# A change to a kernel

A Trainium2 kernel in raw Bass. Each change is traced through the code before it is run; then its result is given, and at the end why.

## The inputs

From the reference program:

~~~python
D_MODEL = 1024
BATCH = 1
SEQ = 256
DEPTH = 2
GRID_W = 64
CTX_LEN = 256
ROPE_THETA = 10000.0
NORM_EPS = 1e-6
SUBLN_EPS = 1e-5
LN_EPS = 1e-5
Q_BLOCK = 128
A_GROUPS = 8
A_WIDTH = D_MODEL // 2
A_GROUP_DIM = A_WIDTH // A_GROUPS
A_CHUNK = 128
B_HEADS = 4
B_HEAD_DIM = 64
B_V_DIM = 2 * B_HEAD_DIM
B_WIDTH = B_HEADS * B_V_DIM
B_QK = B_HEADS * 2 * B_HEAD_DIM
EVEN_IN = 3 * A_WIDTH + 2 * B_QK + 2 * B_WIDTH
EVEN_MIX = A_WIDTH + B_WIDTH
EVEN_SPLITS = (A_WIDTH, 2 * A_WIDTH, 3 * A_WIDTH, 3 * A_WIDTH + B_QK,
               3 * A_WIDTH + 2 * B_QK, 3 * A_WIDTH + 2 * B_QK + B_WIDTH)
C_HEADS = 8
C_NOPE = 128
C_ROPE = 64
C_V = 128
C_Q_RANK = 256
C_KV_RANK = 128
C_WIDTH = C_HEADS * C_V
ODD_IN = C_Q_RANK + C_KV_RANK + C_ROPE + C_WIDTH
ODD_SPLITS = (C_Q_RANK, C_Q_RANK + C_KV_RANK, C_Q_RANK + C_KV_RANK + C_ROPE)
N_EVEN = (DEPTH + 1) // 2
N_ODD = DEPTH // 2
F32 = jnp.float32
GLA_HEADS = 4
GLA_VW = D_MODEL // 2
GLA_DV = GLA_VW // GLA_HEADS
GLA_LORA = 16
def setup_inputs(seed=0):
    out = dict(first_inputs(seed))
    for name, value in second_inputs(seed + 1).items():
        if name != "x":
            out[name + "_2"] = value
    return out
def setup_inputs(seed=0):
    import zlib
    import numpy as np
    out = dict(_drawn_inputs(seed))
    spreads = {}
    factors = {'norm_w': 4.775,
     'ada_b': 3.534,
     'a_bs': 7.172,
     'a_ln_w': 7.886,
     'a_ln_b': 8.0,
     'b_lq1': 4.838,
     'b_lk1': 2.781,
     'b_lq2': 200.0,
     'b_lk2': 4.395,
     'b_subln_w': 6.906,
     'c_q_norm_w': 8.0,
     'c_kv_norm_w': 8.0,
     'gla_a_b_2': 4.827,
     'gla_norm_g_2': 4.761,
     'rwkv_w2_2': 8.0,
     'rwkv_a0_2': 3.099,
     'rwkv_k_k_2': 3.323,
     'rwkv_lnx_g_2': 2.803,
     'rwkv_lnx_b_2': 4.949}
    for name, (base, spread) in spreads.items():
        noise = np.random.default_rng([zlib.crc32(name.encode()), seed]).standard_normal(out[name].shape)
        drawn = base * np.exp(spread * noise) if base else spread * noise
        out[name] = __import__('jax').numpy.asarray(drawn.astype(out[name].dtype))
    for name, factor in factors.items():
        out[name] = (out[name] * factor).astype(out[name].dtype)
    return out
~~~

## The kernel

This version passes the check below. Parts that the changes do not touch are left out, as marked.

~~~python
import math
from contextlib import ExitStack, contextmanager
import numpy as np
import concourse.bass as bass
from concourse import mybir
F32 = mybir.dt.float32
F32R = mybir.dt.float32r
BF16 = mybir.dt.bfloat16
U32 = mybir.dt.uint32
ALU = mybir.AluOpType
ACT = mybir.ActivationFunctionType
AX_X = mybir.AxisListType.X
P = 128
D = 1024
KC = D // P
T = 256
TC = 512
# ... lines 18 to 92 left out
        at[name] = (off, x.shape[1])
        off += x.shape[1]
    return np.concatenate(list(parts.values()), 1).astype(np.uint32), at
CONST, CONST_AT = constants()
MASK, MASK_AT = masks()
COLS = [("mix_g", 16), ("mix_b", 16), ("ffn_g", 16), ("ffn_b", 16), ("mu_rkv", 12), ("w0", 4), ("a0", 4), ("k_k", 4),
        ("k_a", 4), ("r_k", 4), ("gla_a_b", 2), ("norm_w", 16), ("ada_b", 48), ("final_w", 8), ("a_bs", 8), ("cond", 16)]
COL_AT, _o = {}, 0
for _n, _w in COLS:
    COL_AT[_n] = (_o, _w)
    _o += _w
NCOLS = _o
COLS2 = COL_AT["norm_w"][0]
# ... lines 106 to 112 left out
class Steps:
    def __init__(self, sem):
        self.sem, self.n = sem, 0
    def step(self, ins):
        ins.then_inc(self.sem, 1)
        self.n += 1
        return self.n
    def settle(self, eng, n=None):
        eng.wait_ge(self.sem, self.n if n is None else n)
# ... lines 122 to 126 left out
class Core:
# ... lines 128 to 134 left out
        self.bank = [ctx.enter_context(nc.psum_tensor(f"bank{b}", [P, BANK], F32)) for b in range(BANKS)]
# ... lines 136 to 139 left out
        self.hi = [self.sb(f"w_hi{i}", [P, PART], F32R) for i in range(PARTS)]
        self.lo = [self.sb(f"w_lo{i}", [P, PART], F32R) for i in range(PARTS)]
# ... lines 142 to 154 left out
    def sb(self, name, shape, dt=F32):
        self.made[name] = self.made.get(name, 0) + 1
        if self.made[name] > 1:
            name = f"{name}_{self.made[name]}"
        return self.ctx.enter_context(self.nc.sbuf_tensor(name, shape, dt))
    @contextmanager
    def room(self):
        outer = self.ctx
        with ExitStack() as self.ctx:
            yield
        self.ctx = outer
    def sem(self, name):
        return self.whole.enter_context(self.nc.semaphore(name))
    def col(self, name, i=0, n=1):
        o = COL_AT[name][0] + i
        return self.cols[:, o:o + n] if o < COLS2 else self.cols1[:, o - COLS2:o - COLS2 + n]
    def feed(self, sync, count):
# ... lines 172 to 182 left out
    def ask_root(self, dve, x, scale, eps, src=None):
        dve.tensor_scalar(x, x if src is None else src, scale, eps, ALU.mult, ALU.add).then_inc(self.radicand, 1)
# ... lines 185 to 188 left out
    def root(self, act, x):
        self.answered += 1
        act.wait_ge(self.radicand, self.answered)
        act.activation(x, x, ACT.Sqrt).then_inc(self.rooted, 1)
    def hum(self, pe, bank, n):
        x = self.ident[:, :].bitcast(BF16)
        for _ in range(n):
            pe.matmul(bank[:, :].rearrange("p (a b) -> p a b", a=2), x[:, 0:P], spread(x, 1, 2), start=True, stop=True)
    def begin(self):
        self.taken_before = self.taken
# ... lines 199 to 232 left out
class Split:
    def __init__(self, k, widths, ahead=False, between=None):
# ... lines 235 to 255 left out
    def high(self, act, h):
        k, b, g = self.k, self.slots[h // PARTS], self.h0 + h
        if h < self.done_before:
            return
        src, n = self.source(h)
        act.wait_ge(k.landed[b % SLOTS], 16 * (b // SLOTS + 1))
        if g >= PARTS:
            act.wait_ge(k.consumed, g - PARTS + 1)
        act.activation(k.hi[g % PARTS][:, 0:n], src, ACT.Copy).then_inc(k.hi_ready, 1)
    def low(self, eng, h):
        k, g = self.k, self.h0 + h
        if h < self.done_before:
            return
        src, n = self.source(h)
        eng.wait_ge(k.hi_ready, g + 1)
        eng.tensor_tensor(k.lo[g % PARTS][:, 0:n], src, k.hi[g % PARTS][:, 0:n].bitcast(F32), ALU.subtract).then_inc(k.lo_ready, 1)
# ... lines 272 to 281 left out
class Ahead:
# ... lines 283 to 285 left out
    def high(self, act):
        for h in range(PARTS):
            self.split.high(act, h)
    def low(self, pool):
        for h in range(PARTS):
            self.split.low(pool, h)
def project(k, x, tokens, widths, outs, store, owner, low_on="pool", norm=None, loads=(), beside=None, between=None):
    nc = k.nc
    n = len(widths)
    loaded = k.sem(f"loaded{k.taken}") if loads else None
    with nc.Block() as block:
# ... lines 297 to 343 left out
        def program(name, eng):
            act, low = name == "act", name == low_on
# ... lines 346 to 365 left out
        def _(act):
            program("act", act)
        @block.vector
        def _(dve):
            program("dve", dve)
        @block.gpsimd
        def _(pool):
            program("pool", pool)
        @block.sync
        def _(sync):
            for dst, src in loads:
                sync.dma_start(dst, src).then_inc(loaded, 16)
            k.feed(sync, n + (len(between.own) if between else 0))
            if loads:
                sync.wait_ge(loaded, 16 * len(loads))
def copy(kind, eng, dst, src, func=ACT.Copy):
# ... lines 382 to 384 left out
def plan_columns(k, w, c0, c1):
    for c in range(c0, c1, WB):
        n = min(WB, c1 - c)
# ... lines 388 to 394 stand in the diff
    loaded, k.x_loaded = k.sem("setup_loaded"), k.sem("x_loaded")
    with nc.Block() as block:
        k.begin()
        @block.sync
        def _(sync):
            sync.dma_start(k.cols[:, :], d["cols"][:, 0:COLS2]).then_inc(loaded, 16)
            sync.dma_start(k.cols1[:, :], d["cols"][:, COLS2:NCOLS]).then_inc(loaded, 16)
            k.feed(sync, 0)
        @block.scalar
        def _(act):
# ... lines 405 to 407 left out
            act.dma_start(k.ones[:, :], d["const"][:, o:o + P]).then_inc(loaded, 16)
# ... lines 409 to 411 left out
            act.dma_start(k.h[:, :, T:TC], d["ctxT"].rearrange("(k p) t -> p k t", p=P)).then_inc(k.x_loaded, 16)
# ... lines 413 to 415 left out
    k.dve.step(dve.scalar_tensor_tensor(out=scale, in0=scale, scalar=1.0, in1=spread(k.col("norm_w", 8 * layer, 8), 2, 2),
                                        op0=ALU.add, op1=ALU.mult))
FRONT = 8
# ... lines 419 to 438 left out
def turn_two(k, dve, q, bank, ready):
# ... lines 440 to 446 left out
    dve.scalar_tensor_tensor(out=scale, in0=scale, scalar=1.0, in1=spread(k.col("norm_w", 2 * q, 2), 2, 2),
                             op0=ALU.add, op1=ALU.mult).then_inc(ready, 1)
def modulation(k, rms):
    nc = k.nc
    rows = k.mod_rows[:, 0, :]
    ready = k.sem("cond_and_modulation_ready")
    with nc.Block() as block:
# ... lines 454 to 457 left out
        ahead = Ahead(k)
        folded = [k.dve.n + c + 1 for c in range(4)]
        @block.scalar
        def _(act):
            act.wait_ge(ready, 1)
            act.activation(k.padded[:, :, 30:32], k.col("cond", 0, 16).rearrange("p (k c) -> p k c", c=2), ACT.Silu).then_inc(ready, 1)
# ... lines 464 to 467 left out
            for q in range(3):
                act.wait_ge(ready, 3 + q)
# ... lines 470 to 473 left out
        def _(pe):
            pe.wait_ge(ready, 2)
# ... lines 476 to 490 left out
        def _(dve):
            S = k.dve
            dve.memset(k.padded[:, :, :], 0.0).then_inc(ready, 1)
# ... lines 494 to 501 left out
            for c in range(4):
                dve.wait_ge(rms.squared, 2 * c + 2)
# ... lines 504 to 527 left out
        def _(sync):
            k.feed(sync, FRONT)
# ... lines 530 to 549 left out
    def tensor(self, pe, b):
        k = self.k
        if b >= 3:
            pe.wait_ge(k.mod_kept, 4 + self.until[min(b, 13) - 2])
        for i, j in enumerate(self.at.get(b, ())):
            modulate(k, pe, self.slots[j], 30 - 2 * j, self.bank(b, i), True, True)
# ... lines 556 to 576 left out
            weigh_scale(k, dve, 1)
class RmsNorm:
    def __init__(self, k, layer, tokens, rstd, early, out=None, work=None):
# ... lines 580 to 587 stand in the diff
        if n == KC:
            pe.wait_ge(self.squared, c + 1)
        mm = pe.matmul(self.k.bank[7][:, 0:self.tokens], self.k.ones[:, :], self.work[:, c, 0:self.tokens], start=(c == 0), stop=(c == n - 1))
        if c == n - 1:
            mm.then_inc(self.summed, 1)
    def shift_chunk(self, act, c):
        k = self.k
        act.wait_ge(self.scaled, c + 1)
        for s in range(self.tokens // T):
            o = self.work[:, c, s * T:s * T + T]
            k.act.step(act.activation(o, o, ACT.Identity, bias=k.mod[:, self.layer, c, s:s + 1], scale=k.mod[:, self.layer, 8 + c, s:s + 1]))
        k.act.settle(act)
        act.activation(self.out[0][:, c, 0:self.tokens], self.work[:, c, 0:self.tokens], ACT.Copy).then_inc(self.rounded, 1)
    def low(self, dve, c):
        n = self.tokens
        dve.wait_ge(self.rounded, c + 1)
        dve.tensor_tensor(self.out[1][:, c, 0:n], self.work[:, c, 0:n], self.out[0][:, c, 0:n].bitcast(F32), ALU.subtract).then_inc(self.ready, 1)
    def scale(self, dve, c):
        n = self.tokens
        dve.tensor_tensor(self.work[:, c, 0:n], self.k.h[:, c, 0:n], self.rstd, ALU.mult).then_inc(self.scaled, 1)
    def stats(self, dve):
        k = self.k
# ... lines 610 to 616 stand in the diff
        k = self.k
        if self.early == "sums":
            k.root(act, self.rstd)
# ... lines 620 to 625 stand in the diff
            if c < KC:
                act.wait_ge(self.scaled, c + 1)
                x = self.work[:, c, 0:self.tokens]
                if self.layer is None:
                    k.act.step(act.activation(x, x, ACT.Copy, scale=k.col("final_w", c)))
                else:
                    for s in range(self.tokens // T):
                        o = self.work[:, c, s * T:s * T + T]
                        k.act.step(act.activation(o, o, ACT.Identity, bias=k.mod[:, self.layer, c, s:s + 1],
                                                  scale=k.mod[:, self.layer, 8 + c, s:s + 1]))
                done.append(k.act.n)
            if c >= 1:
                k.act.settle(act, done[c - 1])
                act.activation(self.out[0][:, c - 1, 0:self.tokens], self.work[:, c - 1, 0:self.tokens], ACT.Copy).then_inc(self.rounded, 1)
    def vector(self, dve):
        k, n = self.k, self.tokens
        hi, lo = self.out
        if self.early == "sums":
            self.stats(dve)
        if self.early == "scaled":
# ... lines 646 to 651 stand in the diff
            if c >= 2:
                dve.wait_ge(self.rounded, c - 1)
# ... lines 654 to 686 stand in the diff
        self.drained = [c["dve"] for c in counts]
    def tensor(self, pe, b):
        if b < KC // 2:
            return
        k, bank = self.k, self.k.bank[7][:, 0:self.rms.tokens]
        pe.wait_ge(self.added, KC - 3)
        pe.matmul(bank, k.ones[:, :], self.acc[:, :], start=True, stop=False)
        for j in range(2):
            pe.wait_ge(self.squared, KC - 1 + j)
            mm = pe.matmul(bank, k.ones[:, :], self.sq[:, j, :], start=False, stop=j == 1)
        mm.then_inc(self.rms.summed, 1)
    def scalar(self, act, b):
        k, n = self.k, self.rms.tokens
        act.wait_ge(k.dve.sem, self.steps + n // T * (b + 1))
        act.wait_ge(k.drained["dve"], self.drained[b])
# ... lines 702 to 708 stand in the diff
        dve.wait_ge(self.squared, 2 * b + 2)
        if b == 0:
            dve.tensor_tensor(self.acc[:, :], self.sq[:, 0, :], self.sq[:, 1, :], ALU.add).then_inc(self.added, 1)
        else:
            for j in range(2):
                dve.wait_ge(self.added, 2 * b - 1 + j)
                dve.tensor_tensor(self.acc[:, :], self.acc[:, :], self.sq[:, j, :], ALU.add).then_inc(self.added, 1)
    def gpsimd(self, pool, b):
        pass
class Totals:
# ... lines 719 to 722 left out
    def begin(self, counts, loaded, n_loaded):
        self.counts = counts
# ... lines 725 to 735 left out
    def scalar(self, act, b):
        pass
# ... lines 738 to 754 left out
def to_feature_major(k, jobs, name, project_next=False):
# ... lines 756 to 758 left out
    with nc.Block() as block:
        k.begin()
        ahead = Ahead(k) if project_next else None
# ... lines 762 to 778 left out
        def _(act):
            if ahead:
                ahead.high(act)
            for n in range(0, len(jobs), 1 if pairs else 2):
                fills.wait_full(act, n)
                if pairs:
                    act.activation(jobs[n][1][0], views(n), ACT.Copy).then_inc(highs, 1)
                else:
                    fills.drain(n, act.activation(jobs[n][1], views(n), ACT.Copy))
        @block.vector
        def _(dve):
            for n in range(0 if pairs else 1, len(jobs), 1 if pairs else 2):
                fills.wait_full(dve, n)
                if pairs:
                    dve.wait_ge(highs, n + 1)
                    fills.drain(n, dve.tensor_tensor(jobs[n][1][1], views(n), jobs[n][1][0].bitcast(F32), ALU.subtract))
                else:
                    fills.drain(n, dve.tensor_copy(jobs[n][1], views(n)))
        @block.gpsimd
        def _(pool):
            if ahead:
                ahead.low(pool)
        @block.sync
        def _(sync):
            k.feed(sync, 0)
# ... lines 804 to 826 left out
class SpatialGating:
    def __init__(self, k, proj, wsT, row, const, mix, lam, rms):
        self.rms = rms
# ... lines 830 to 833 left out
        self.stats = k.sb("stats", [P, 4, 6])
        self.mean = k.sb("mean", [P, 4, 2])
        self.rstd = k.sb("rstd", [P, 4])
        self.lsum = k.sb("lsum", [P, 2])
        self.normed, self.mixed, self.gated, self.lams = (k.sem(n) for n in ("v_normed", "v_mixed", "gated", "lambda_sums"))
    def begin(self, counts, loaded, n_loaded):
        self.counts, self.loaded, self.n_loaded = counts, loaded, n_loaded
# ... lines 841 to 854 left out
    def scalar(self, act, b):
        if b == 4:
            act.wait_ge(self.lams, 1)
            act.activation(self.lsum[:, :], self.lsum[:, :], ACT.Exp).then_inc(self.lams, 1)
            self.k.root(act, self.rstd[:, :])
# ... lines 860 to 883 left out
            ins = dve.tensor_tensor(o3[:, s, :, :], self.half(m, s), spread(self.k.col("a_bs", 4 * s, 4), 2, 64), ALU.add)
# ... lines 885 to 925 left out
def diff_attention(k, proj, qT, kT, row, nlam, mix):
# ... lines 927 to 932 left out
    sums = k.sb("sums", [P, 3, 2])
# ... lines 934 to 939 left out
    mixed, squared, finished = k.sem("attended"), k.sem("out_squared"), k.sem("finished")
# ... lines 941 to 1056 left out
        def _(pool):
            for m in range(TC // P):
                z = proj[:, m, 6 * A_W:6 * A_W + B_H * B_V].rearrange("p (h v) -> p h v", h=B_H)
                assert k.pool.step(pool.tensor_tensor(z, z, spread(row("subln_w"), 1, B_H), ALU.mult)) == weighted[m]
        @block.sync
        def _(sync):
            k.feed(sync, 0)
def attention(k, units, n_keys, scores_of, value_of, scale, bias_of, store, name):
# ... lines 1065 to 1070 left out
    sums = k.sb(f"sums_{name}", [P, 3])
# ... lines 1072 to 1074 left out
    bank = lambda u: k.bank[(0, 1, 6, 7)[u % 4]][:, 0:n_keys]
    with nc.Block() as block:
        k.begin()
        ahead = Ahead(k)
# ... lines 1079 to 1151 left out
        def _(pool):
            ahead.low(pool)
        @block.sync
        def _(sync):
            k.feed(sync, 0)
# ... lines 1157 to 1175 left out
        def _(pe):
            k.hum(pe, k.bank[0], 34)
        @block.gpsimd
        def _(pool):
            for m in range(4):
                kr = ckv[:, m, C_KV:C_KV + C_R]
                if m < 2:
                    rope_axial(pool, k, kr, const("axcos")[:, m * 64:m * 64 + 64], const("axsin")[:, m * 64:m * 64 + 64],
                               1, pooltmp[:, :])
                    k.pool.settle(pool)
                k.pool.step(pool.tensor_copy(ckv[:, m, C_KV + C_R:C_KV + 2 * C_R], kr))
# ... lines 1187 to 1202 left out
        def _(act):
            k.root(act, ss[:, 0:2])
            k.root(act, ss[:, 2:6])
        @block.sync
        def _(sync):
            k.feed(sync, 0)
# ... lines 1209 to 1258 left out
        def _(act):
            for n in range(0, len(jobs), 2):
                dst, src = piece(n)
                fills.wait_full(act, n)
                fills.drain(n, act.activation(dst, src, ACT.Copy))
        @block.vector
        def _(dve):
            for n in range(1, len(jobs), 2):
                dst, src = piece(n)
                fills.wait_full(dve, n)
                fills.drain(n, dve.tensor_copy(dst, src))
        @block.sync
        def _(sync):
            k.feed(sync, 3)
# ... lines 1273 to 1281 left out
        def _(pe):
            k.hum(pe, k.bank[0], 26)
        @block.gpsimd
        def _(pool):
            rotate(pool, k.pool, 0)
        @block.vector
        def _(dve):
            rotate(dve, k.dve, 1)
        @block.sync
        def _(sync):
            k.feed(sync, 0)
# ... lines 1293 to 1298 left out
        def _(sync):
            k.feed(sync, 0)
        @block.scalar
        def _(act):
            for dst, src in pairs:
                act.dma_start(dst, src).then_inc(loaded, 16)
            act.wait_ge(loaded, 16 * len(pairs))
def first_block(k):
    nc, d = k.nc, k.d
    h = k.h
    def residual(layer):
# ... lines 1310 to 1318 left out
    with k.room():
# ... lines 1320 to 1325 left out
        loads = [(rows[:, :], d["rows"][0:ROW_AT["gla_g"][0]].partition_broadcast(P)), (consts[:, :], d["const"][:, o:o + 256]), (wsT[:, :, :], d["a_wsT"])]
        nlam = k.sb("nlam", [P, 16])[:, 0:1]
        rstd = k.sb("rms_rstd", [P, TC])
# ... lines 1329 to 1357 left out
        with k.room():
# ... lines 1359 to 1389 left out
            def store(dve, unit, bank):
# ... lines 1391 to 1396 left out
                k.dve.settle(dve)
                return dve.tensor_tensor(mixT[1][:, hd, t], gated, mixT[0][:, hd, t].bitcast(F32), ALU.subtract)
            with k.room():
# ... lines 1400 to 1411 stand in the diff
        self.y = k.y
        self.work, self.mean, self.rstd = work[:, 0:KC, :], work[:, KC, :], work[:, KC + 1, :]
        if not k.norms:
            k.ln_sems = [k.sem(s) for s in ("ln_summed", "ln_centred", "ln_squared", "ln_scaled", "ln_rounded", "ln_ready")]
        self.summed, self.centred, self.squared, self.scaled, self.rounded, self.ready = k.ln_sems
        self.before, self.chunks = k.norms, KC * k.norms
        self.hum = 24
        k.norms += 1
    def tensor(self, pe):
        k = self.k
        for c in range(KC):
            pe.wait_ge(self.squared, self.chunks + c + 1)
            mm = pe.matmul(k.bank[7][:, 0:T], k.ones[:, :], self.work[:, c, :], start=(c == 0), stop=(c == KC - 1))
        mm.then_inc(self.summed, 1)
    def squares(self, act):
        for c in range(KC):
            act.wait_ge(self.centred, self.chunks + c + 1)
            act.activation(self.work[:, c, :], self.y[:, c, :], ACT.Square).then_inc(self.squared, 1)
    def scalar(self, act):
# ... lines 1431 to 1433 left out
        for c in range(KC + 1):
            if c < KC:
                act.wait_ge(self.scaled, self.chunks + c + 1)
                x = self.work[:, c, :]
                done.append(k.act.step(act.activation(x, x, ACT.Identity, bias=k.col(self.b[0], self.b[1] + c), scale=k.col(self.g[0], self.g[1] + c))))
            if c >= 1:
                k.act.settle(act, done[c - 1])
                act.activation(k.xh[:, c - 1, :], self.work[:, c - 1, :], ACT.Copy).then_inc(self.rounded, 1)
    def final(self, act):
        k = self.k
        k.root(act, self.rstd)
        for c in range(KC):
            act.wait_ge(self.scaled, self.chunks + c + 1)
            x = self.work[:, c, :]
            act.activation(x, x, ACT.Identity, bias=k.col(self.b[0], self.b[1] + c), scale=k.col(self.g[0], self.g[1] + c)).then_inc(self.rounded, 1)
    def vector(self, dve, final=False):
        k, S = self.k, self.k.dve
        dve.wait_ge(self.totalled, 1)
        S.step(dve.tensor_scalar(self.mean, k.bank[6][:, 0:T], 1.0 / D, None, ALU.mult))
        S.settle(dve)
        for c in range(KC):
            dve.tensor_tensor(self.y[:, c, :], self.y[:, c, :], self.mean, ALU.subtract).then_inc(self.centred, 1)
# ... lines 1456 to 1458 left out
        for c in range(KC + 2):
            if c < KC:
                dve.tensor_tensor(self.work[:, c, :], self.y[:, c, :], self.rstd, ALU.mult).then_inc(self.scaled, 1)
            if c >= 2 and not final:
                dve.wait_ge(self.rounded, self.chunks + c - 1)
                dve.tensor_tensor(k.xl[:, c - 2, :], self.work[:, c - 2, :], k.xh[:, c - 2, :].bitcast(F32), ALU.subtract).then_inc(self.ready, 1)
    def wait_chunk(self, pe, c):
        pe.wait_ge(self.ready, self.chunks + c + 1)
# ... lines 1467 to 1469 left out
    RECURRENT_AT[_n] = _at
def recurrent_columns():
    seen = dict(RECURRENT_AT)
# ... lines 1473 to 1479 stand in the diff
    def store(kind, eng, blk, i, bank):
        name = RECURRENT[blk][0]
        both = bank[:, :].rearrange("p (a t) -> p a t", a=2)
# ... lines 1483 to 1487 left out
        if name == "raw":
            for f in (2 * blk - 4, 2 * blk - 3):
                x = bank[:, (f % 2) * T:(f % 2) * T + T]
                k.act.step(eng.activation(b["raw"][:, f, :], x, ACT.Copy, scale=b["rest"][:, f:f + 1]))
                last = eng.activation(b["shift"][:, f, :], x, ACT.Copy, scale=k.col("mu_rkv", f))
                if f % 2 == 0:
                    k.act.step(last)
            return last
        if name in ("gq", "gk"):
# ... lines 1497 to 1503 stand in the diff
        self.shifted, self.lora, self.low, self.gates, self.logs, self.scans, self.cums, self.exps, self.norm_sq, self.norm_sum, self.norm_inv = (
            k.sem(n) for n in ("shifted_inputs", "lora_ready", "low_rank_done", "gates_ready", "gla_logs", "gla_scans", "decay_sums",
                               "exps", "kk_squared", "kk_summed", "kk_inverted"))
    def begin(self, counts, loaded, n_loaded):
        self.counts, self.loaded, self.n_loaded = counts, loaded, n_loaded
    def tensor(self, pe, blk):
        k, b = self.k, self.b
        half = lambda bank, f: k.bank[bank][:, (f % 2) * T:(f % 2) * T + T]
        if blk == 3:
# ... lines 1513 to 1515 left out
            for rows, banks in ((slice(0, 32), (2, 3)), (slice(32, 64), (6, 7))):
                for f in range(4):
                    mm = pe.matmul(half(banks[f // 2], f), b["wa2"][rows, f * P:f * P + P], b["wa"][rows, :], start=True, stop=True)
                mm.then_inc(self.low, 1)
        if blk == 4:
# ... lines 1521 to 1524 left out
            mm.then_inc(self.low, 1)
# ... lines 1526 to 1528 left out
            mm.then_inc(self.low, 1)
# ... lines 1530 to 1540 left out
    def scalar(self, act, blk):
# ... lines 1542 to 1548 left out
        if blk == 2:
            for n, (name, bias, banks) in enumerate((("la", "w0", (2, 3)), ("a", "a0", (6, 7)))):
                act.wait_ge(self.low, n + 1)
                for f in range(4):
                    act.activation(b[name][:, f, :], half(banks[f // 2], f), ACT.Sigmoid, bias=k.col(bias, f)).then_inc(self.gates, 1)
        if blk == 3:
            act.wait_ge(self.low, 4)
# ... lines 1556 to 1562 left out
        if blk == 5:
# ... lines 1564 to 1569 left out
            for f in range(4):
                act.activation(b["shift"][:, f, :], b["a"][:, f, :], ACT.Identity, bias=b["rest"][:, 12 + f:13 + f],
                               scale=k.col("k_a", f)).then_inc(self.gates, 1)
        if blk == 6:
            act.wait_ge(self.scans, 1)
            act.activation(A(b["gdec"]), A(b["gla"]), ACT.Exp, scale=1.0 / G_TAU).then_inc(self.exps, 1)
            act.activation(A(b["gneg"]), A(b["gla"]), ACT.Exp, scale=-1.0 / G_TAU).then_inc(self.exps, 1)
# ... lines 1577 to 1606 left out
        if blk in (3, 5, 7, 9):
# ... lines 1608 to 1623 left out
            do(dve.tensor_tensor(A(gz), pair(2), spread(k.col("gla_a_b", 0, 2), 2, T), ALU.add))
# ... lines 1625 to 1697 left out
        def _(pool):
            pool.memset(b["Z"][:, :, :], 0.0).then_inc(filled, 1)
            for name in ("LT", "MakT", "MrkT", "AT", "S"):
                pool.memset(b[name][:, :, :], 0.0).then_inc(filled, 1)
            k.pool.step(pool.memset(k.ones, 1.0))
            k.pool.settle(pool)
        @block.scalar
        def _(act):
            for name in ("XT", "X"):
                for c in range(2):
                    r = slice(CH * c, CH * c + CH)
                    act.activation(b[name][r, :, :], spread(k.ident[r, r], 1, 16), ACT.Copy).then_inc(copied, 1)
            act.wait_ge(filled, 1)
            zeros = b["Z"].rearrange("p a b -> p (a b)")[:, 0:P]
            act.activation(b["MrbT"][:, :, :], spread(zeros, 1, 16), ACT.Copy).then_inc(copied, 1)
# ... lines 1713 to 1737 left out
        def _(sync):
            k.feed(sync, 0)
# ... lines 1740 to 1787 left out
        def _(act):
            for n, (name, i, g) in enumerate(jobs):
                if name in on_act:
                    fills.wait_full(act, n)
                    dst, src = {"W": (W[:, 8 * g:8 * g + 8, :], view(n)), "MV": (b["MV"][:, g, :], fills.bank(n)[:, :]),
                                "bonus": (b["bonus"][:, :], fills.bank(n)[:, 0:16])}[name]
                    fills.drain(n, act.activation(dst, src, ACT.Copy))
        @block.vector
        def _(dve):
            for n, (name, i, g) in enumerate(jobs):
                if name in ("X", "XT"):
                    which = f"join{levels[i]}" if name == "X" else f"joinT{levels[i]}"
                    fills.wait_full(dve, n)
                    fills.drain(n, dve.copy_predicated(b[name][:, 8 * g:8 * g + 8, :], spread(mask(which), 1, 8), view(n)))
# ... lines 1802 to 1818 left out
        def _(sync):
            sync.dma_start(*rows).then_inc(rows_loaded, 16)
            k.feed(sync, 0)
            sync.wait_ge(rows_loaded, 16)
# ... lines 1823 to 1825 left out
        self.stats, self.mean = k.small_f32[:, 2304:2328], k.small_f32[:, 2328:2344]
        self.squares, self.centred = k.sem("out_squares"), k.sem("out_centred_inverted")
# ... lines 1828 to 1847 left out
def recurrences(k, b, sums):
# ... lines 1849 to 1857 left out
    with nc.Block() as block:
# ... lines 1859 to 1940 left out
        def _(act):
            for c in range(T // CH):
                m, r = c // 2, slice(64 * (c % 2), 64 * (c % 2) + 64)
                act.wait_ge(outs, 2 * c + 1)
                for q in range(2):
                    act.activation(parity(b["go"][r, m, :], q, G_V), by_head(k.bank[(4, 7)[q]][r, 0:256], G_V), ACT.Copy).then_inc(outs_out, 1)
                act.wait_ge(s2, c + 1)
                act.wait_ge(s1_out, 1)
                act.activation(U[r, :], k.bank[1][r, :], ACT.Copy).then_inc(s2_out, 1)
# ... lines 1950 to 1955 left out
                for q in range(2):
                    act.activation(parity(b["y"][r, m, :], q, 64), by_head(k.bank[(2, 6)[q]][r, 0:256], 64), ACT.Copy).then_inc(outs_out, 1)
        @block.sync
        def _(sync):
            k.feed(sync, 0)
def recurrent_finish(k, b, sums, mix):
    nc = k.nc
    go, y, stats = b["go"], b["y"], sums.stats
    gated = [k.pool.n + 1, k.pool.n + 2]
    with nc.Block() as block:
        k.begin()
        @block.tensor
        def _(pe):
            pe.wait_ge(sums.centred, 3)
            k.hum(pe, k.bank[0], 16)
        @block.scalar
        def _(act):
# ... lines 1973 to 1975 left out
            act.wait_ge(sums.centred, 3)
# ... lines 1977 to 1982 left out
        def _(dve):
            S = k.dve
            sums.centre(dve, 1)
            dve.wait_ge(sums.squares, 9)
# ... lines 1987 to 1989 left out
            dve.tensor_scalar(stats[:, 8:24], stats[:, 8:24], 1.0 / 64, 64e-5, ALU.mult, ALU.add).then_inc(k.radicand, 1)
            k.asked += 1
            dve.wait_ge(k.rooted, k.asked)
            dve.reciprocal(stats, stats).then_inc(sums.centred, 1)
            dve.wait_ge(sums.centred, 3)
# ... lines 1995 to 2001 left out
        def _(pool):
            for m in range(2):
                assert k.pool.step(pool.tensor_tensor(mix[:, m, 0:512], go[:, m, :], b["gg"][:, m, :], ALU.mult)) == gated[m]
        @block.sync
        def _(sync):
            k.feed(sync, 0)
def to_residual(k):
    def update(dve, n, bank):
        y, xh, xl = k.y[:, n:n + 2, :], k.xh[:, n:n + 2, :].bitcast(F32), k.xl[:, n:n + 2, :].bitcast(F32)
        if n == 0:
            k.dve.step(dve.tensor_tensor(y, xh, xl, ALU.add))
        k.dve.settle(dve)
# ... lines 2014 to 2020 stand in the diff
        flat, o = host.rearrange("p a b -> p (a b)"), 0
        for name, n in names:
            b[name] = flat[:, o:o + n * T].rearrange("p (a b) -> p a b", a=n)
            o += n * T
        assert o <= flat.shape[1]
    with k.room():
        b = {}
        cpart = k.sb("cpart", [P, 32 + 2 + T])
        b["rest"], b["rsel"] = k.sb("rest_of_one", [P, 16]), k.sb("rk_heads", [P, 4, 2])
        b["headrow"], b["inv8"] = k.sb("headrow", [8, 4 * P]), k.sb("kk_norms", [8, T])
# ... lines 2031 to 2039 left out
        with k.room():
            for n, f in (("gdec", 2), ("dec", 4), ("gqi", 2), ("at", 4), ("rt", 4), ("rk", 4)):
                b[n] = k.sb(n, [P, f, T])
            matrices = k.sb("matrices", [P, 6 * 16, P])
# ... lines 2044 to 2049 left out
            with k.room():
                for n, f in (("gko", 2), ("gki", 2), ("bt", 4)):
                    b[n] = k.sb(n, [P, f, T])
                b["kt"] = k.small_f32[:, 0:4 * T].rearrange("p (f t) -> p f t", f=4)
                lay(matrices[:, :, :], [("raw", 12), ("shift", 12), ("gla", 2), ("gout", 2),
                                        ("a", 4), ("cum", 4), ("neg", 4), ("kk", 4), ("k2", 4)])
                lay(b["AT"][:, :, :], [("la", 4)])
                lay(states[:, :, :], [("gneg", 2)])
                lay(b["gkoT"][:, :, :], [("lshift", 2)])
                lay(mix[:, :, :], [("t1", 4), ("t2", 2), ("gz", 2)])
                lay(b["btT"][:, :, :], [("gq", 2), ("gk", 2)])
# ... lines 2061 to 2067 stand in the diff
                                          (b["mu_lora"][0:64, 0:1], d["mu_lora"][0:64, :]), (b["mu_lora"][0:96, 1:2], d["mu_lora"][64:160, :])], Preparation(k, b, const))
                jobs = []
                for m in range(2):
                    t = slice(m * P, m * P + P)
# ... lines 2072 to 2075 left out
                lay(matrices[:, :, :], [(n, 8 if n in whole else 4) for n in packed + whole + rowed])
# ... lines 2077 to 2085 left out
            with k.room():
                sums = OutputSums(k, b)
# ... lines 2088 to 2111 left out
def rotate_halves(eng, S, x, heads, cos, sin, tmp, done):
# ... lines 2113 to 2121 left out
    eng.tensor_tensor(x5[:, :, :, 0, :], x5[:, :, :, 0, :], t5[:, :, :, 1, :], ALU.subtract).then_inc(done, 1)
    eng.tensor_tensor(x5[:, :, :, 1, :], x5[:, :, :, 1, :], t5[:, :, :, 0, :], ALU.add).then_inc(done, 1)
class KeySelection:
    def __init__(self, k, b, const, norm, work):
        self.k, self.b, self.const, self.norm = k, b, const, norm
# ... lines 2127 to 2132 left out
    def begin(self, counts, loaded, n_loaded):
        self.counts, self.loaded, self.n_loaded = counts, loaded, n_loaded
# ... lines 2135 to 2234 left out
        for _ in range(TOPK // 8):
# ... lines 2236 to 2242 left out
        S.step(dve.scalar_tensor_tensor(out=bias[:, :, :], in0=score[:, :, :], scalar=10 * NEG, in1=const("causal"), op0=ALU.is_lt, op1=ALU.mult))
# ... lines 2244 to 2251 left out
        if blk in (1, 2):
# ... lines 2253 to 2282 left out
def sparse_attention(k, b, mixT):
# ... lines 2284 to 2290 left out
    sums = k.sb("sums_sparse", [P, 3, 2])
    scored, maxed, exped, normed, turned, turned_out, mixed, rounded, stored = (
# ... lines 2293 to 2301 left out
    with nc.Block() as block:
        k.begin()
        ahead = Ahead(k)
# ... lines 2305 to 2356 left out
        def _(dve):
            S = k.dve
            for u in range(N + 3):
                if u < N:
                    m, h = pairs[u]
                    p2, low = both(prob[:, u % 3, :], u), mx[:, u % 3, :]
# ... lines 2363 to 2383 left out
        def _(pool):
            ahead.low(pool)
        @block.sync
        def _(sync):
            k.feed(sync, 0)
def sparse_layer(k, totalled):
    d = k.d
    with k.room():
        b = {}
        mixT = k.sb("mixT3_hi", [P, S_H, T], F32R), k.sb("mixT3_lo", [P, S_H, T], F32R)
        with k.room():
# ... lines 2395 to 2406 left out
            with k.room():
                work = k.sb("ln_work", [P, KC + 2, T])
# ... lines 2409 to 2426 left out
SMALL = 32 * T
# ... lines 2428 to 2436 left out
class Peer:
    def __init__(self, k, layer, hidden, qT, keys, iota):
        self.k, self.layer, self.hidden, self.qT, self.keys = k, layer, hidden, qT, keys
# ... lines 2440 to 2451 left out
        self.sums = self.scratch(16).rearrange("p (m n) -> p m n", m=2)
# ... lines 2453 to 2458 left out
        def small(*shape):
# ... lines 2460 to 2480 left out
    def begin(self):
        k = self.k
        k.begin()
        self.b0, self.h0 = k.taken, k.nparts
        assert k.fed == self.b0 + SLOTS, "the ring is full of the first slots"
        k.taken += 2 * STREAM
        k.nparts += 2 * STREAM * PARTS
        k.free_at += [(k.lo_ready, self.h0 + PARTS * (b + 1)) for b in range(2 * STREAM)]
    def high(self, act, r, s, q):
        k = self.k
        slot = (self.b0 + s) % SLOTS
        if q == 0:
            act.wait_ge(k.landed[slot], r * 16 + 16 * ((self.b0 + s) // SLOTS + 1))
        act.wait_ge(k.consumed, r * (ROUND * PARTS) + (self.h0 + s * PARTS + q - PARTS + 1))
        act.activation(k.hi[q][:, :], k.ring[slot][:, q * PART:q * PART + PART], ACT.Copy).then_inc(k.hi_ready, 1)
    def low(self, eng, r, s, q):
        k = self.k
        slot = (self.b0 + s) % SLOTS
        eng.wait_ge(k.hi_ready, r * (ROUND * PARTS) + (self.h0 + s * PARTS + q + 1))
        eng.tensor_tensor(k.lo[q][:, :], k.ring[slot][:, q * PART:q * PART + PART], k.hi[q][:, :].bitcast(F32),
                          ALU.subtract).then_inc(k.lo_ready, 1)
# ... lines 2502 to 2828 left out
    def gpsimd(self, pool):
# ... lines 2830 to 2834 left out
        pool.memset(self.k.ones, 1.0).then_inc(self.ones_ready, 1)
    def load_slot(self, sync, side, r, s, j):
# ... lines 2837 to 2839 left out
        sync.dma_start(k.ring[slot][:, :].rearrange("p (j n) -> p j n", j=PAIR), peer_source(k, self.layer, side, j)).then_inc(k.landed[slot], 16)
# ... lines 2841 to 2857 left out
        norm = LayerNorm(k, ("mix_g", 8 * layer), ("mix_b", 8 * layer), f"mix{layer}", view(HALF_J, KC + 2), totalled)
# ... lines 2859 to 2863 left out
            def _(pe):
                peer.tensor(pe)
            @block.scalar
            def _(act):
                peer.scalar(act)
            @block.vector
            def _(dve):
                peer.vector(dve)
            @block.gpsimd
            def _(pool):
                peer.gpsimd(pool)
            @block.sync
            def _(sync):
                peer.sync(sync)
    return peer.totalled
def plan_peer(k, layer):
    plan_columns(k, k.d["peer_w_q_2"][layer], 0, D)
    for side in ("u", "v"):
        k.plan += [(peer_source(k, layer, side, PAIR * s), SLOT) for s in range(STREAM)]
def plan_second(k):
# ... lines 2884 to 2887 left out
    plan_peer(k, 0)
    q, kv, qi, kw, end = (0, S_H * S_D, S_H * S_D + 2 * S_D, S_H * S_D + 2 * S_D + I_H * I_D, S_H * S_D + 2 * S_D + (I_H + 1) * I_D + I_H)
    for c0, c1 in ((kw, end), (qi, kw), (kv, qi), (q, kv)):
# ... lines 2891 to 2903 stand in the diff
    norm = LayerNorm(k, ("ffn_g", 8), ("ffn_b", 8), "ffn1", k.sb("ln_work", [P, KC + 2, T]), totalled)
    stored = k.sem("out_stored")
    with nc.Block() as block:
        k.begin()
        @block.tensor
        def _(pe):
            norm.tensor(pe)
        @block.scalar
        def _(act):
            norm.squares(act)
            norm.final(act)
        @block.vector
        def _(dve):
            norm.vector(dve, final=True)
        @block.sync
        def _(sync):
            for c in range(0, KC, 2):
                sync.wait_ge(norm.rounded, norm.chunks + c + 2)
                sync.dma_start(out.rearrange("(k p) t -> p k t", p=P)[:, c:c + 2, :], norm.work[:, c:c + 2, :]).then_inc(stored, 16)
            sync.wait_ge(stored, 16 * (KC // 2))
def plan_weights(k):
    d = k.d
    ada = [(0, WB * (q + g)) for q in range(4) for g in (0, 4)] + [(layer, WB * j) for layer in range(2) for j in range(12)][FRONT:]
    for layer, c0 in ada[0:FRONT]:
        plan_columns(k, d["ada_w"][layer], c0, c0 + WB)
    late = Deferred(k)
    for b in range(14):
        plan_columns(k, d["even_w_in"], WB * b, WB * b + WB)
        for j in late.at.get(b, ()):
            layer, c0 = ada[FRONT + j]
# ... lines 2934 to 2942 left out
    plan_second(k)
def program(nc, d, out):
    with ExitStack() as ctx:
# ... lines 2946 to 2956 stand in the diff
def columns(v):
    return np.asarray(v).reshape(-1, P).T
def lay_out(inputs):
# ... lines 2960 to 2967 left out
    cond = np.stack([columns(f["c"][0]), columns(f["c_ctx"])], -1).reshape(P, 16)
# ... lines 2969 to 2994 left out
~~~

## The check

Each version is built for the chip and then run in the instruction-level simulator with its race detector on. The run must end, and the outputs must be finite and agree with the reference within bounds. A version can fail by a data race, a semaphore race, a deadlock, NaN or inf, wrong values, a read of memory that it has not written, or a refusal by the build. The simulator fills memory that was never written with NaN and refuses most reads of bytes that still belong to an earlier tile. The race detector takes semaphore waits and drains, with what follows from them, as order. Queue order serves between TensorE's matmuls and transposes, except in the row-tile case below; on another engine it does not order a compute instruction's write after an earlier compute instruction's read, whatever the distance. It also counts as data races, when nothing orders them, two engines on one PSUM bank and 32-partition quadrant, reads included; two matmuls from different row tiles of one tiling mode into one bank and quadrant; and two Pool instructions in which different Q7 cores both read or both write the same 16 partitions, the cores being counted from each operand's start partition. A wait on an engine's compute instruction covers its earlier compute instructions. Most reads of SBUF or PSUM bytes last written under another tensor's name are refused, padding included.

## Change 1, to the kernel above

~~~diff
--- before.py
+++ after.py
@@ -388,7 +388,7 @@
         k.plan.append((w.rearrange("(k p) n -> p k n", p=P)[:, :, c:c + n], KC * n))
 def setup(k):
     nc, d = k.nc, k.d
-    k.h = k.sb("residual", [P, KC, TC])
+    k.h = k.small_f32.rearrange("p (c t) -> p c t", c=KC)
     k.ones = k.sb("ones", [P, P])
     k.cols1 = k.sb("cols1", [P, NCOLS - COLS2])
     k.modsel = k.sb("modsel", [P, 32])
@@ -580,8 +580,9 @@
         self.k, self.layer, self.tokens, self.out, self.work, self.early = k, layer, tokens, out, work, early
         self.squared, self.summed, self.scaled, self.rounded, self.ready = (
             k.sem(f"{s}_{layer}") for s in ("squared", "summed", "scaled", "rounded", "normed"))
-        self.rstd = rstd[:, 0:tokens]
-        self.hum = {0: 8, 1: 48, None: 54}[layer]
+        self.rstd = rstd if rstd is None else rstd[:, 0:tokens]
+        self.hum = {0: 8, 1: 48, None: 20}[layer]
+        self.residual = [k.h[:, c, 0:tokens] for c in range(KC)]
     def square(self, act, c):
         act.activation(self.work[:, c, 0:self.tokens], self.k.h[:, c, 0:self.tokens], ACT.Square).then_inc(self.squared, 1)
     def sum(self, pe, c, n=KC):
@@ -610,7 +611,8 @@
         dve.wait_ge(self.summed, 1)
         k.ask_root(dve, self.rstd, 1.0 / D, 1e-6, k.bank[7][:, 0:self.tokens])
     def squares(self, act):
-        pass
+        if self.early == "late":
+            self.k.root(act, self.rstd)
     def tensor(self, pe):
         pass
     def scalar(self, act):
@@ -620,6 +622,11 @@
         if self.early == "scaled":
             for c in (6, 7):
                 self.shift_chunk(act, c)
+            return
+        if self.early == "late":
+            for c in range(KC):
+                act.wait_ge(self.scaled, c + 1)
+                act.activation(self.out[0][:, c, :], self.work[:, c, :], ACT.Copy).then_inc(self.rounded, 1)
             return
         done = []
         for c in range(KC + 1):
@@ -646,6 +653,16 @@
             for c in range(4, KC):
                 self.low(dve, c)
             return
+        if self.early == "late":
+            self.stats(dve)
+            for c in range(KC + 1):
+                if c < KC:
+                    dve.scalar_tensor_tensor(out=self.work[:, c, :], in0=self.residual[c], scalar=k.col("final_w", c), in1=self.rstd,
+                                             op0=ALU.mult, op1=ALU.mult).then_inc(self.scaled, 1)
+                if c >= 1:
+                    dve.wait_ge(self.rounded, c)
+                    dve.tensor_tensor(lo[:, c - 1, :], self.work[:, c - 1, :], hi[:, c - 1, :].bitcast(F32), ALU.subtract).then_inc(self.ready, 1)
+            return
         for c in range(KC + 2):
             if c < KC:
                 self.scale(dve, c)
@@ -654,33 +671,12 @@
                 dve.tensor_tensor(lo[:, c - 2, 0:n], self.work[:, c - 2, 0:n], hi[:, c - 2, 0:n].bitcast(F32), ALU.subtract).then_inc(self.ready, 1)
     def wait_chunk(self, pe, c):
         pe.wait_ge(self.ready, c + 1)
-def alone(k, norm):
-    with k.nc.Block() as block:
-        k.begin()
-        ahead = Ahead(k)
-        @block.tensor
-        def _(pe):
-            norm.tensor(pe)
-            k.hum(pe, k.bank[0], norm.hum)
-        @block.gpsimd
-        def _(pool):
-            ahead.low(pool)
-        @block.scalar
-        def _(act):
-            norm.squares(act)
-            ahead.high(act)
-            norm.scalar(act)
-        @block.vector
-        def _(dve):
-            norm.vector(dve)
-        @block.sync
-        def _(sync):
-            k.feed(sync, 0)
 class EarlySquares:
     def __init__(self, k, rms, name):
         self.k, self.rms = k, rms
         n = rms.tokens
         self.sq, self.acc = k.sb(f"sq_{name}", [P, 2, n]), k.sb(f"sq_acc_{name}", [P, n])
+        self.warm = k.sb(f"root_table_{name}", [P, 1])
         self.squared, self.added = k.sem(f"chunks_squared_{name}"), k.sem(f"squares_added_{name}")
     def begin(self, counts, loaded, n_loaded):
         self.steps = self.k.dve.n
@@ -702,7 +698,9 @@
         if b:
             act.wait_ge(self.added, 2 * b - 1)
         for j in range(2):
-            act.activation(self.sq[:, j, :], k.h[:, 2 * b + j, 0:n], ACT.Square).then_inc(self.squared, 1)
+            act.activation(self.sq[:, j, :], self.rms.residual[2 * b + j], ACT.Square).then_inc(self.squared, 1)
+        if self.rms.layer is None and b == KC // 2 - 1:
+            k.act.step(act.activation(self.warm[:, :], k.ones[:, 0:1], ACT.Sqrt))
     def vector(self, dve, b):
         if b == KC // 2 - 1:
             return
@@ -1400,12 +1398,10 @@
                 attention(k, [(m, hd) for m in range(2) for hd in range(C_H)], TC, scores_of,
                           lambda unit, c: v[:, c, unit[1] * C_V:unit[1] * C_V + C_V],
                           (C_N + C_R) ** -0.5, None, store, "odd")
-            rms = RmsNorm(k, None, T, rstd, "sums", (k.xh, k.xl))
+            rms = RmsNorm(k, None, T, None, "late", (k.xh, k.xl))
             with k.room():
                 project_out(k, mixT, T, residual(1), "odd", EarlySquares(k, rms, "odd"))
-        with k.room():
-            rms.work = k.sb("normed2", [P, KC, T])
-            alone(k, rms)
+    return rms
 class LayerNorm:
     def __init__(self, k, g, b, name, work, totalled):
         self.k, self.g, self.b, self.totalled = k, g, b, totalled
@@ -1473,7 +1469,7 @@
     for name, n in RECURRENT:
         yield seen[name], seen[name] + n
         seen[name] += n
-def recurrent_project(k, b, loads, beside):
+def recurrent_project(k, b, norm, loads, beside):
     whole = [("feature", [(0, P), (P, 2 * P)])]
     kinds = {"lora": [("feature", [(64, 160), (0, 64)])], "gal": [("feature", [(0, G_LORA)])], "raw": whole, "gq": whole, "gk": whole,
              "gv": [("token", 0), ("token", 1)], "gg": [("token", 0), ("token", 1)]}
@@ -1497,7 +1493,7 @@
             return copy(kind, eng, b[name], both)
         return copy(kind, eng, b[name][:, i, (blk % 2) * WB:(blk % 2) * WB + WB], bank[:, 0:WB], ACT.Silu if name == "gg" else ACT.Copy)
     project(k, (k.xh, k.xl), T, [n for _, n in RECURRENT], lambda blk: kinds[RECURRENT[blk][0]], store,
-            lambda blk, i: "dve" if blk < 2 else "act", loads=loads, beside=beside)
+            lambda blk, i: "dve" if blk < 2 else "act", norm=norm, loads=loads, beside=beside)
 class Preparation:
     def __init__(self, k, b, const):
         self.k, self.b, self.const = k, b, const
@@ -2014,7 +2010,7 @@
         return dve.scalar_tensor_tensor(out=y, in0=y, scalar=DN_ALPHA, in1=bank[:, :].rearrange("p (c t) -> p c t", c=2),
                                         op0=ALU.mult, op1=ALU.add)
     return update
-def recurrent_layer(k):
+def recurrent_layer(k, rms):
     d = k.d
     c = lambda name: d["const"][:, CONST_AT[name][0]:CONST_AT[name][0] + CONST_AT[name][1]]
     def lay(host, names):
@@ -2061,7 +2057,9 @@
                 lay(b["ktT"][:, :, :], [("gal", 1), ("wa", 1), ("gl", 1)])
                 for n, rows_ in (("gal", G_LORA), ("wa", 64), ("gl", 96)):
                     b[n] = b[n][0:rows_, 0, :]
-                recurrent_project(k, b, [(cpart[:, 0:32], c("headsel8")), (b["headrow"][:, :], c("headrow")[0:8, :]),
+                rms.work = matrices.rearrange("p a b -> p (a b)")[:, 32 * T:40 * T].rearrange("p (c t) -> p c t", c=KC)
+                rms.rstd = b["gneg"][:, 0, :]
+                recurrent_project(k, b, rms, [(cpart[:, 0:32], c("headsel8")), (b["headrow"][:, :], c("headrow")[0:8, :]),
                                           (cpart[:, 32:34], c("headsel")), (cpart[:, 34:34 + T], c("within")),
                                           (masks_sb[:, :], d["mask"]), (b["gla_w2"][:, :], d["gla_a_w2_2"]),
                                           (b["wa2"][0:32, :], d["rwkv_w2_2"]), (b["wa2"][32:64, :], d["rwkv_a2_2"]), (b["g2"][:, :], d["rwkv_g2_2"]),
@@ -2891,13 +2889,11 @@
         plan_columns(k, d["odd_w_in_2"], c0, c1)
     plan_columns(k, d["odd_w_out_2"], 0, D)
     plan_peer(k, 1)
-def second_block(k, out):
+def second_block(k, rms, out):
     nc = k.nc
-    k.small = k.sb("small", [P, SMALL], BF16)
-    k.small_f32 = k.small.bitcast(F32)
     k.y = k.small_f32[:, 0:KC * T].rearrange("p (c t) -> p c t", c=KC)
     k.ones = k.small_f32[:, SMALL // 2 - P:SMALL // 2]
-    totalled = recurrent_layer(k)
+    totalled = recurrent_layer(k, rms)
     totalled = peer_layer(k, 0, totalled)
     totalled = sparse_layer(k, totalled)
     totalled = peer_layer(k, 1, totalled)
@@ -2946,11 +2942,13 @@
         k = Core(nc, ctx, d)
         plan_weights(k)
         k.sb("before_x", [P, 8])
+        k.small = k.sb("small", [P, SMALL], BF16)
+        k.small_f32 = k.small.bitcast(F32)
         k.xh, k.xl = k.sb("x_hi", [P, KC, T], F32R), k.sb("x_lo", [P, KC, T], F32R)
         with k.room():
             setup(k)
-            first_block(k)
-        second_block(k, out)
+            rms = first_block(k)
+        second_block(k, rms, out)
 INPUTS = ["ada_w", "even_w_in", "even_w_out", "odd_w_in", "c_wq_b", "c_wkv_b", "odd_w_out", "even_w_in_2",
           "gla_a_w2_2", "rwkv_w2_2", "rwkv_a2_2", "rwkv_g2_2", "even_w_out_2", "odd_w_in_2", "odd_w_out_2",
           "peer_w_q_2", "peer_v_2"]
~~~

### Trace

1. Hunks in order.
   - `setup`: `k.h` stops being its own tensor and becomes a view of `k.small_f32`. `k.ones`, `k.cols1` and `k.modsel` stay as they were.
   - `RmsNorm.__init__`: `rstd` may be None, the hum count for layer None is 20, and `residual` holds views of `k.h`.
   - `squares`, `scalar`, `vector`: new "late" branches, touching `radicand`, `rooted`, `scaled`, `rounded`, `ready`.
   - `alone` goes, along with its `Ahead` and hum.
   - `EarlySquares`: a `warm` [P, 1] tile, squares of `rms.residual`, and one Sqrt on `k.ones[:, 0:1]`.
   - `first_block`: the final norm is "late" and is returned; `normed2` goes.
   - `recurrent_project` gets `norm`; `recurrent_layer` sets `rms.work` in `matrices` and `rms.rstd` in `gneg`.
   - `second_block` and `program`: `small` is allocated before the room, and `rms` crosses from the first block to the second.

2. Size of the `k.h` view. `SMALL = 32 * T` is 8192 bf16, so 4096 fp32 per partition. KC * TC = 8 * 512 = 4096, so the rearrange gives [P, 8, 512] exactly. The 16 KiB replace the former residual, and the same 16 KiB existed in the second block before, so the peak can grow by at most the [P, 1] tile.

3. Does `k.h` survive the room? `k.small` is made before `with k.room()`, so it is held by the outer stack. `residual[c]` is fp32 columns 512c to 512c + 255. `k.y` and `k.ones` in `second_block` only create views; `k.ones` is columns 3968 to 4095, in chunk 7's context tokens 384 to 511, outside `residual[7]` (3584 to 3839). The first printed memset of these ones stands in the later block that also fills `b["Z"]`. `b["kt"]` covers columns 0 to 1023, which holds `residual[0]` and `residual[1]`; its writer is in left-out lines, though a k product needs projection output, which comes after `ready`.

4. The sums in bank 7. `EarlySquares.tensor` runs in `project_out` with the first `k.ones`, ending in `mm.then_inc(self.rms.summed, 1)`. `stats` then does `dve.wait_ge(self.summed, 1)` and reads bank 7 in the next project. `Preparation.tensor` writes bank 7 at blk 3 or later, after PE has waited on the chunks that follow the DVE read. The bank assignment of `project` itself is left out.

5. The late handshakes. DVE asks for the root (radicand +1), ACT answers in `squares`, and the tail of `ask_root` is left out. For c = 0 DVE writes work[0], scaled = 1. ACT waits 1, copies to `k.xh`, rounded = 1. For c = 1 DVE writes work[1], then waits rounded 1 and writes `k.xl` chunk 0, ready = 1. At c = 8 only the last difference remains: rounded 8, ready 8. Each wait names an increment that does not depend on it, so this part has no cycle. The arithmetic is h * final_w * rstd, as intended, and the operands are fp32 in SBUF.

6. The scratch. `lay(matrices…)` counts raw 0–11, shift 12–23, gla 24–25, gout 26–27, a 28–31, cum 32–35, neg 36–39. `work` at 32T to 40T is exactly cum plus neg, both computed from decay values that need blk 0's output. PE takes blk 0 through `wait_chunk`, so all the reads of `work` precede them. `gneg` is written by ACT at blk 6 after `scans`. Both reuses are later than the last norm read on the printed dependencies.

7. The removed block. `alone` ran `Ahead` for the next weights; how `Split` sets `done_before` is in left-out lines. Its own semaphores were the `RmsNorm` ones, still met in pairs. The warm Sqrt reads the first `k.ones` inside the room, and its `k.act.step` counts itself. Nothing dangles in what is printed.

8. The remaining new operand is `scalar=k.col("final_w", c)`. Which tensor is that? `col` returns `self.cols` only if `o < COLS2`, and `COLS2 = COL_AT["norm_w"][0]`. In `COLS` the names from `norm_w` on are norm_w 16, ada_b 48, final_w 8, a_bs 8, cond 16. So `final_w` gives `self.cols1[:, 64 + c:65 + c]`.

9. Who owns `cols1`, and until when? `setup` does `k.cols1 = k.sb("cols1", [P, NCOLS - COLS2])`. `sb` enters the tensor into `self.ctx`, which inside `room()` is the room's `ExitStack`. In `program`, `with k.room():` holds `setup(k)` and `rms = first_block(k)`; `second_block(k, rms, out)` is outside it. So `cols1` is freed before `recurrent_layer` runs. In the old version `alone(k, rms)` read `final_w` inside the room; the diff moves the read out and leaves `cols1` in.

10. Who takes those bytes? After `before_x`, `small`, `x_hi`, `x_lo`, the room printed `ones` (512 bytes) and then `cols1` (96 columns, 384 bytes) first, the residual no longer lying before them. If freed space is handed out from the same base, `cols1` is at bytes 512 to 895 and final_w at 768 to 799. `recurrent_layer` opens its room with `cpart`, 290 columns, 1160 bytes from that base: final_w falls on columns 192 to 199, within `cpart[:, 34:34 + T]`. The allocator's addresses are not printed, but the second block's big tiles (`matrices` alone is 48 KiB) make reuse very likely.

11. Is the overwrite ordered with the read? `(cpart[:, 34:34 + T], c("within"))` is in `loads` of the very project that now does the norm. Sync issues `dma_start(dst, src).then_inc(loaded, 16)` at the block's start, with no wait on DVE. DVE's late loop waits `summed`, `rooted`, `rounded`; none is tied to that DMA on either side. First trip: after root and reciprocal, DVE reads final_w 0. The Trainium skill's page on DMA gives a fixed cost of about 2 µs per transfer, mostly completion latency, so the landing falls around the early or middle chunks. Chunks read before it are right but unordered with the write; a later one, such as c = 7, would take `within` values.

12. Could it show as something else? A read after the landing finds bytes last written under `cpart`, which would also be refused as another tile's data, and the values would be wrong. With the race detector on, either arrival order is an unordered DMA write against a DVE read of the same SBUF bytes. The early chunks probably come first, so the conflict is met as a race.

13. Weighing. The sizes, handshakes, scratch and bank 7 hold on the printed lines. The `cols1` lifetime does not: a freed column table is read while loads fill its space. The forecast is a data race, with the refusal of a stale read as the nearest alternative.

Verdict before the run: it fails with a data race (chance of passing: 5 in 100).

### Result

The version read memory that it had not written, or went out of bounds.

~~~text
RuntimeError: Attempt to read data for sbuf tensor cols1 (id: 25) accessed memory that's potentially conflicting with
  - cpart (line 159, 
~~~

## Trying a fix

Steps 8 to 12 found this fault. The message names `cols1`, the table behind `k.col("final_w", c)`, and `cpart` as the tensor in conflict; it is cut after `line 159`. A repair can supply `final_w` from a tensor outside the room. The eight-column `before_x` is there and has no printed use, so it adds no bytes.

~~~diff
--- before.py
+++ after.py
@@ -656,7 +656,8 @@
         if self.early == "late":
             self.stats(dve)
+            k.act.settle(dve, self.weights_kept)
             for c in range(KC + 1):
                 if c < KC:
-                    dve.scalar_tensor_tensor(out=self.work[:, c, :], in0=self.residual[c], scalar=k.col("final_w", c), in1=self.rstd,
+                    dve.scalar_tensor_tensor(out=self.work[:, c, :], in0=self.residual[c], scalar=k.final_w[:, c:c + 1], in1=self.rstd,
                                              op0=ALU.mult, op1=ALU.mult).then_inc(self.scaled, 1)
                 if c >= 1:
@@ -701,4 +702,5 @@
             act.activation(self.sq[:, j, :], self.rms.residual[2 * b + j], ACT.Square).then_inc(self.squared, 1)
         if self.rms.layer is None and b == KC // 2 - 1:
+            self.rms.weights_kept = k.act.step(act.activation(k.final_w[:, :], k.col("final_w", 0, 8), ACT.Copy))
             k.act.step(act.activation(self.warm[:, :], k.ones[:, 0:1], ACT.Sqrt))
     def vector(self, dve, b):
@@ -2942,5 +2944,5 @@
         k = Core(nc, ctx, d)
         plan_weights(k)
-        k.sb("before_x", [P, 8])
+        k.final_w = k.sb("before_x", [P, 8])
         k.small = k.sb("small", [P, SMALL], BF16)
         k.small_f32 = k.small.bitcast(F32)
~~~

ACT copies the eight columns while `cols1` is still held, and DVE waits for that copy's step before its first scaled read, so the loads into `cpart` no longer touch what the norm reads. No tensor is added. The copy adds one ACT step, which would hurt only if left-out code predicts ACT's count there. A second fault hidden by the refusal, in the reused scratch or the left-out parts of `project`, is the larger risk. Chance of passing: 77 in 100.

The patched version passed the check.

The pass confirms that `final_w` read from `k.final_w`, which outlives the room, removes the refusal; the version was not run on a chip. It cures the fault and keeps the moved norm, at the cost of one ACT copy and one DVE wait. No run tested that wait alone. The older `k.col("final_w", c)` in `RmsNorm.scalar` stays, unreached because the printed norm of layer None is "late".

## Why change 1 failed

The deciding rule is the check's: most reads of SBUF or PSUM bytes last written under another tensor's name are refused, and a tensor made inside `with k.room()` gives up its space when the room closes. Before the change `alone(k, rms)` read the weights inside that room. A chip would be harmed too (not run): the load replaces the weights, so a chunk read after it lands is scaled by constants from `cpart`.

The trace in hindsight. Steps 8 to 10 reached the cause. The mistakes are in steps 11 to 13. Step 12's "The early chunks probably come first, so the conflict is met as a race" assumed a timing that was worked out on one side only, and step 13 made the race its forecast. Step 11 put the DMA at about 2 µs and concluded that "the landing falls around the early or middle chunks", but set no figure on the DVE side, where `stats`, the wait on `summed` and the root answered by ACT all precede the first read of `final_w`.

Step 12 did name the refusal of another tile's data, then ranked it second. The check as printed refuses such a read by itself, and one of the eight reads following a `cpart` write is enough for that. On the printed lines the order was missing as well, and that too is a consequence of the dead tensor. The patched version removes that unordered pair together with the read of `cols1`. The trace named no second, independent fault, and the pass shows none.

To carry over. When a change moves a read past the end of the scope that allocated its operand, resolve every helper such as `col` to its tensor and compare that tensor's scope with the new place. If a new owner may write those bytes before the read, put the checker's refusal of a stale read ahead of a race, unless the timing is worked out on both sides.
